# A change to a kernel

A Trainium2 kernel in raw Bass. Each change is traced through the code before it is run; then its result is given, and at the end why.

## The inputs

From the reference program:

~~~python
D_MODEL = 1024
BATCH = 1
SEQ = 512
DEPTH = 1
HEAD_DIM = 64
ROPE_THETA = 10000.0
RMS_EPS = 1e-6
NEG_INF = -1e30
Q_BLOCK = 64
A_HEADS = 8
IDX_HEADS = 8
IDX_DIM = 32
DSA_TOPK_MAX = 256
B_HEADS = 8
B_KV_HEADS = 2
B_GROUP = B_HEADS // B_KV_HEADS
CMP_LEN = 32
CMP_STRIDE = 16
CMP_HIDDEN = 128
SLC_LEN = 64
SLC_TOPN = 16
WINDOW = 512
N_GROUPS = 4
EXPERTS_PER_GROUP = 8
N_EXPERTS = N_GROUPS * EXPERTS_PER_GROUP
TOP_K_INNER = 2
D_EXPERT = 256
MOE_BLOCK = 256
IN_SPLITS = (A_HEADS * HEAD_DIM, HEAD_DIM, HEAD_DIM, IDX_HEADS * IDX_DIM, IDX_DIM, IDX_HEADS,
             B_HEADS * HEAD_DIM, 6 * B_KV_HEADS * HEAD_DIM, 3 * B_HEADS, D_MODEL, D_MODEL)
IN_WIDTH = sum(IN_SPLITS)
SPLIT_POINTS = tuple(int(v) for v in np.cumsum(IN_SPLITS)[:-1])
N_HEADS = 8
QK_NOPE_DIM = 128
QK_ROPE_DIM = 64
V_HEAD_DIM = 128
Q_LORA_RANK = 3 * D_MODEL // 8
KV_LORA_RANK = D_MODEL // 4
Q_BLOCK_2 = 128
CONV_CHANNELS = D_MODEL
CONV_WIDTH = 31
D_FF = 4 * D_MODEL
N_BRANCHES = 2
def setup_inputs(seed=0):
    out = dict(first_inputs(seed))
    for name, value in second_inputs(seed + 1).items():
        if name != "x":
            out[name + "_2"] = value
    for name, value in third_inputs(seed + 2).items():
        if name != "x":
            out[name + "_3"] = value
    return out
def setup_inputs(seed=0):
    import zlib
    import numpy as np
    out = dict(_drawn_inputs(seed))
    spreads = {}
    factors = {'b_group': 8.0, 'fox_bf_3': 4.84}
    for name, (base, spread) in spreads.items():
        noise = np.random.default_rng([zlib.crc32(name.encode()), seed]).standard_normal(out[name].shape)
        drawn = base * np.exp(spread * noise) if base else spread * noise
        out[name] = jnp.asarray(drawn.astype(out[name].dtype))
    for name, factor in factors.items():
        out[name] = (out[name] * factor).astype(out[name].dtype)
    return out
~~~

## The kernel

This version passes the check below. Parts that the changes do not touch are left out, as marked.

~~~python
from collections import deque
from contextlib import ExitStack
import numpy as np
import concourse.bass as bass
from concourse import mybir
ALU = mybir.AluOpType
ACT = mybir.ActivationFunctionType
F32 = mybir.dt.float32
F32R = mybir.dt.float32r
U32 = mybir.dt.uint32
I32 = mybir.dt.int32
AX = mybir.AxisListType.X
P = 128
L = 512
D = 1024
NT = 4
# ... lines 17 to 89 left out
        self.go, self.own, self.ends, self.name = engine, own, ends, name
        self.passed, self.last, self.tile = {}, None, 0
    def wait_ge(self, sem, val):
        if val and self.passed.get(sem, 0) < val:
            self.passed[sem] = val
            self.go.wait_ge(sem, val)
    def inc(self, signal, key=None, by=1):
        signal.n += by
        if key is not None:
            assert signal.at.get(key, signal.n) == signal.n, key
            signal.at[key] = signal.n
        self.last = (signal.sem, signal.n)
        return signal.sem, by
# ... lines 103 to 108 left out
        self.slot, self.pieces, self.before, self.freed, self.also = slot, pieces, before, None, []
class Norm:
    def __init__(self, tag, K, n, acc, ring, root, bank):
        self.tag, self.K, self.n, self.acc, self.ring, self.root, self.bank = tag, K, n, acc, ring, root, bank
    def square(self, k):
        return self.acc if k == 0 else self.ring[(k - 1) % len(self.ring)]
def build(nc, a, out):
    with ExitStack() as ctx:
# ... lines 117 to 124 left out
        KB = 1024
# ... lines 126 to 138 left out
        ps = [ctx.enter_context(nc.psum_tensor(f"ps{i}", [P, 512], F32)) for i in range(8)]
        tm = [sb(f"t{i}", [P, 512]) for i in range(8)]
# ... lines 141 to 144 left out
        eps, r2, eidi = col[:, 0:1], col[:, 4:8], col[:, 8:25].bitcast(I32)
# ... lines 146 to 160 left out
        mm, tp = signal("s_mm"), signal("s_tp")
        ev, hi, own_a = signal("s_ev"), signal("s_hi"), signal("s_act")
        dv, lo, own_v = signal("s_dv"), signal("s_lo"), signal("s_dve")
# ... lines 164 to 177 left out
        ident, ones = C("ident"), C("ones")
        sw64, sw32 = C("swap64"), C("swap32")
        def vcol(name, k):
            return vec[:, VCOL[name] + k:VCOL[name] + k + 1]
# ... lines 182 to 189 left out
        def columns(slot, w, cols, K=8):
# ... lines 191 to 197 left out
            return s, slots[slot][:, 0:K * n].rearrange("p (k n) -> p k n", k=K)
# ... lines 199 to 201 left out
        def tile(s, v, K, ring=(0, 1, 2)):
            b = ring[next_pair[0] % len(ring)]
            next_pair[0] += 1
            tiles.append((s, v, K, b, in_pair.get(b)))
            in_pair[b] = len(tiles) - 1
        def stream(slot, w, cols, K=8, ring=(0, 1, 2)):
            s, v = columns(slot, w, cols, K)
            first = len(tiles)
            for c in range(0, sum(m for _, m in cols), P):
                tile(s, v[:, :, c:min(c + P, v.shape[2])], K, ring)
            slabs[s].freed = (lo, ("lo", len(tiles) - 1))
            return list(range(first, len(tiles)))
        def pair_of(t):
            K, n = tiles[t][2], tiles[t][1].shape[2]
            return [b[:, 0:K * n].rearrange("p (k n) -> p k n", k=K) for b in pair[tiles[t][3]]]
        def act_hi(e, upto):
            while e.tile <= min(upto, e.tile_end):
                t = e.tile
                e.wait_ge(*landed(tiles[t][0]))
                if tiles[t][4] is not None:
                    e.wait_ge(*mm(("tile", tiles[t][4])))
                A_(e).activation(pair_of(t)[0], tiles[t][1], ACT.Copy).then_inc(*e.inc(hi, ("hi", t)))
                e.tile += 1
        def dve_lo(e, upto):
            while e.tile <= min(upto, e.tile_end):
# ... lines 227 to 229 left out
                e.go.tensor_tensor(p[1], tiles[t][1], p[0].bitcast(F32), ALU.subtract).then_inc(*e.inc(lo, ("lo", t)))
# ... lines 231 to 233 left out
        def pe_tile(e, t, bank, src, arrived=None):
            e.wait_ge(*lo(("lo", t)))
            p, K = pair_of(t), tiles[t][2]
            for k in range(K):
                high, low = (s[k] if isinstance(s, list) else s[:, k, :] for s in src[0:2])
                if arrived is not None:
                    e.wait_ge(*arrived(k))
                e.go.matmul(bank, p[0][:, k, :], high, start=k == 0, stop=False)
                e.go.matmul(bank, p[0][:, k, :], low, start=False, stop=False)
                i = e.go.matmul(bank, p[1][:, k, :], high, start=False, stop=k == K - 1)
            i.then_inc(*e.inc(mm, ("tile", t)))
# ... lines 245 to 255 left out
        def turns(e, items, key):
            for dst, src in items:
                k = src.shape[0]
                i = e.go.transpose(dst, src, ident[0:k, 0:k])
            i.then_inc(*e.inc(tp, key))
        def act_square(e, N, k, src):
            if k > len(N.ring):
                e.wait_ge(*dv((N.tag, "add", k - len(N.ring))))
            e.go.activation(N.square(k)[:], src, ACT.Square).then_inc(*e.inc(ev, (N.tag, "sq", k)))
        def dve_fold(e, N, k):
            e.wait_ge(*ev((N.tag, "sq", k)))
            if k > 1:
                e.wait_ge(*dv((N.tag, "add", k - 1)))
            e.go.tensor_tensor(N.acc[:], N.acc[:], N.square(k)[:], ALU.add).then_inc(*e.inc(dv, (N.tag, "add", k)))
        def pe_sum(e, N):
            e.wait_ge(*dv((N.tag, "add", N.K - 1)))
            products_at(e, [(N.bank[:, i:i + 1], N.acc[:, P * i:P * i + P], ones[:, 0:1]) for i in range(NT)], (N.tag, "sum"))
        def act_root(e, N):
            e.wait_ge(*mm((N.tag, "sum")))
            e.wait_ge(*dv("eps"))
            e.go.activation(N.root, N.bank[:, 0:NT], ACT.Sqrt, bias=eps, scale=1.0 / N.n).then_inc(*e.inc(ev, (N.tag, "root")))
        def dve_recip(e, N):
            e.wait_ge(*ev((N.tag, "root")))
            e.go.reciprocal(N.root, N.root).then_inc(*e.inc(dv, (N.tag, "recip")))
        def pe_spread(e, N):
            e.wait_ge(*dv((N.tag, "recip")))
            items = []
            for i in range(NT):
# ... lines 284 to 289 stand in the diff
        c1 = 6.28125
        c2 = float(int((TWO - c1) * 2 ** 21) / 2 ** 21)
        c3 = float(TWO - c1 - c2)
        def dve_angles(e, tag, w, pos, ang, kk):
            o = CCOL["invf"][0]
            e.go.tensor_scalar(ang, pos, con[:, o + w:o + w + 1], None, ALU.mult).then_inc(*e.inc(own_v))
            e.wait_ge(*e.last)
            for j, shift in ((0, 0.25), (1, 0.0)):
# ... lines 298 to 300 left out
                e.go.tensor_scalar(kk, kk, 12582912.0, 12582912.0, ALU.add, ALU.subtract).then_inc(*e.inc(own_v))
# ... lines 302 to 347 left out
        first += [(sB, wB, 128, 64, i, "copy", va[:, i, :]) for i in range(NT)]
# ... lines 349 to 351 left out
        first += [(sD, wD, 384, P, i, "copy", vsl[:, i, :]) for i in range(NT)]
        first += [(sE, wE, 288, P, None, "rope32", ki), (sE, wE, 0, P, None, "rope", kwi)]
        first += [(sE, wE, 128, 160, i, "gates", vwi[:, i, :]) for i in range(NT)]
# ... lines 355 to 365 left out
        def p1_sp(e):
# ... lines 367 to 372 left out
            e.go.dma_start(posi1, bass.AP(tensor=src.tensor, offset=src.offset, ap=[[0, P], [1, 512]])
                           ).then_inc(*e.inc(in_pos, 1, 16))
        def p1_act(e):
            for k in range(8):
                e.wait_ge(*in_x[k // 4]("x"))
                act_square(e, n1, k, x[:, k, :])
# ... lines 379 to 381 left out
            for g in range(NG):
# ... lines 383 to 393 left out
                if kind == "gates":
                    i = first[g][4]
                    e.go.activation(dst, b[:, 0:128], ACT.Copy).then_inc(*e.inc(own_a))
                    e.go.activation(gi[:, i, 24:32], b[:, 152:160], ACT.Copy).then_inc(*e.inc(own_a))
                    e.go.activation(gi[:, i, 0:24], b[:, 128:152], ACT.Sigmoid).then_inc(*e.inc(ev, ("p1", g)))
                elif g < 4 or kind == "both":
                    e.go.activation(dst, b[:, 0:n], ACT.Copy, scale=-0.125).then_inc(*e.inc(ev, ("p1", g)))
                else:
                    e.go.activation(dst, b[:, 0:n], ACT.Copy).then_inc(*e.inc(ev, ("p1", g)))
# ... lines 403 to 410 left out
        def p1_dve(e):
            e.go.memset(eps, 1e-6).then_inc(*e.inc(dv, "eps"))
# ... lines 413 to 490 left out
        def cmp_pe(e):
# ... lines 492 to 503 left out
            for which in range(2):
                e.wait_ge(*ev(("row", which)))
# ... lines 506 to 515 left out
        def cmp_act(e):
            for which in range(2):
                e.wait_ge(*mm(("row", which)))
                e.go.activation(pe_row[0:1, which, :], ps[3 * which][0:1, 0:128], ACT.Copy).then_inc(*e.inc(ev, ("row", which)))
            for which in range(2):
                e.wait_ge(*mm(("col", which)))
                e.go.activation(pe_b[:, which, 0:1], ps[3 * which + 2][:, 0:1], ACT.Copy).then_inc(*e.inc(own_a))
# ... lines 523 to 525 left out
            for which in range(2):
                for g in range(2):
                    e.wait_ge(*mm(("cmp", which, g)))
                    b = ps[6 + g] if which == 0 else ps[g]
                    if which == 0:
                        e.go.activation(kc[:, g, 0:31], b[:, 0:31], ACT.Copy).then_inc(*e.inc(ev, ("cmp", which, g)))
                    else:
                        e.go.activation(vc[0:31, g, :], b[0:31, 0:64], ACT.Copy).then_inc(*e.inc(ev, ("cmp", which, g)))
        class Turns:
# ... lines 535 to 552 left out
            def take(self, e, key, dst, src):
# ... lines 554 to 556 left out
                else:
                    e.go.activation(dst, src, ACT.Copy).then_inc(*e.inc(ev, ("take", key)))
# ... lines 559 to 721 left out
        def att1_act(e):
            e.tile_end = gate_t[15]
            e.wait_ge(*dv(("roped", len(turned_) - 1)))
            for t in range(LAST):
                if t < NU:
# ... lines 727 to 731 left out
                    if kind == "c":
                        e.go.activation(sv_of(t), sv_of(t), ACT.Exp, scale=-1.0).then_inc(*e.inc(ev, ("exp", t)))
# ... lines 734 to 738 left out
                if sc:
# ... lines 740 to 742 left out
                    e.wait_ge(*dv(("acc", k - 1)))
                    e.go.activation(tm[6][:, 0:n], turns1.bank(("sc", k))[:, 0:n], ACT.Relu).then_inc(*e.inc(ev, ("relu", k)))
                if t < 4:
                    for k in (2 * t, 2 * t + 1):
                        e.go.activation(hpE[0][:, k, :], h[:, k, :], ACT.Copy).then_inc(*e.inc(ev, ("hpE", k)))
# ... lines 748 to 750 left out
                if m is not None and s == 4:
# ... lines 752 to 755 left out
                    e.go.activation(gates1[m], ps[7][:], ACT.Copy).then_inc(*e.inc(ev, ("gate", m)))
                    if m + 2 < 16:
                        act_hi(e, gate_t[m + 2])
        def att1_dve(e):
            e.tile_end = gate_t[15]
            side = side0 = sel = None
            for t in range(LAST):
                if t < NU:
# ... lines 764 to 767 left out
                    if kind == "c":
# ... lines 769 to 775 left out
                        e.go.tensor_reduce(M[:, 0:8], sv, AX, ALU.min).then_inc(*e.inc(own_v))
                        e.wait_ge(*e.last)
                        e.go.tensor_tensor(sv, sv, wide(M[:, 0:8], 31), ALU.subtract).then_inc(*e.inc(dv, ("mx2", t)))
# ... lines 779 to 786 left out
                if t < NU and ni < NT:
                    n, acc = P * (ni + 1), work[ni % 2]
                    if st < 8:
# ... lines 790 to 792 left out
                        if st == 0:
                            e.go.tensor_scalar(acc[:, 0:n], tm[6][:, 0:n], wcol, None, ALU.mult).then_inc(*e.inc(dv, ("acc", k)))
                        else:
                            e.wait_ge(*side)
                            e.go.scalar_tensor_tensor(out=acc[:, 0:n], in0=tm[6][:, 0:n], scalar=wcol, in1=acc[:, 0:n],
                                                      op0=ALU.mult, op1=ALU.add).then_inc(*e.inc(dv, ("acc", k)))
                    elif st == 8:
                        e.wait_ge(*side)
                        e.go.tensor_tensor(acc[:, 0:n], acc[:, 0:n], cm(ni), ALU.subtract).then_inc(*e.inc(own_v))
                    else:
                        e.wait_ge(*side)
                        e.go.max(mx8, acc[:, 0:n]).then_inc(*e.inc(own_v))
                        e.wait_ge(*e.last)
                        e.go.match_replace(acc[:, 0:n], mx8, acc[:, 0:n], GONE).then_inc(*e.inc(own_v))
                    side = e.last
                if t < NU and t % PER == 0 and t // PER:
                    i = t // PER
                    n, acc = P * (i + 1), work[i % 2]
                    e.wait_ge(*side0)
                    e.go.tensor_scalar(acc[:, 0:n], acc[:, 0:n], -2e38, FAR, ALU.is_gt, ALU.mult).then_inc(*e.inc(own_v))
                    sel = e.last
                side0 = side
                if 0 <= t - 1 < NU and units1[t - 1][0] == "c":
# ... lines 816 to 819 left out
                    e.go.tensor_reduce(S[:, 0:8], sv, AX, ALU.add).then_inc(*e.inc(dv, ("sum", 4 * i)))
# ... lines 821 to 869 left out
        def merge_pe(e, M, src, then=None):
# ... lines 871 to 876 left out
                pe_tile(e, M.wy[m], ps[3 + m % 3][:], M.parts, (lambda k: dv((M.tag, "low", k))) if m == 0 else None)
                if then is not None:
                    then(m)
        def merge_act(e, M, ready=None, then=None):
            for m in range(8):
                act_hi(e, M.tiles[m] + 2)
                if m == 0:
                    for other, key in M.free:
                        e.wait_ge(*other(key))
                    for k in range(8):
                        e.wait_ge(*M.done(k))
                        e.go.activation(M.parts[0][:, k, :], M.src[:, k, :], ACT.Copy).then_inc(*e.inc(ev, (M.tag, "high", k)))
# ... lines 889 to 898 left out
        def merge_dve(e, M, then=None):
            for m in range(8):
                dve_lo(e, M.tiles[m] + 2)
                if m == 0:
                    for k in range(8):
                        e.wait_ge(*ev((M.tag, "high", k)))
                        e.go.tensor_tensor(M.parts[1][:, k, :], M.src[:, k, :], M.parts[0][:, k, :].bitcast(F32), ALU.subtract
                                           ).then_inc(*e.inc(dv, (M.tag, "low", k)))
# ... lines 907 to 924 left out
        def split_act(e, pairs_, src, tag, arrived=None):
            for k in range(8):
                if arrived is not None:
                    e.wait_ge(*arrived(k))
                e.go.activation(pairs_[0][:, k, :], src[:, k, :], ACT.Copy).then_inc(*e.inc(ev, (tag, k)))
# ... lines 930 to 955 left out
        def mixE_act(e):
            e.tile_end = E_END - 1
            act_hi(e, yE_t[1])
            for w_ in range(2):
                e.wait_ge(*tp(("turn", NT - 1, w_ == 0)))
            for w_ in range(2):
                for k in range(4):
                    e.wait_ge(*turns1.taken(("turn", NT - 1, w_ == 0)))
                    e.go.activation(brE[w_][0][k], brE[w_][2][:, k, :], ACT.Copy).then_inc(*e.inc(ev, ("brE", w_, k)))
# ... lines 965 to 967 left out
            def high(k):
                e.wait_ge(*dv(("mE", k)))
                e.wait_ge(*mm(("tile", gate_t[15])))
                e.go.activation(hpE[0][:, k, :], merged1[:, k, :], ACT.Copy).then_inc(*e.inc(ev, ("hpE2", k)))
# ... lines 972 to 987 left out
        def grown(e, k):
            e.go.activation(h[:, k, :], x[:, k, :], ACT.Copy, scale=vcol("norm_ffn", k)).then_inc(*e.inc(ev, ("h2", k)))
        def mixE_dve(e):
            e.tile_end = E_END - 1
            for w_ in range(2):
                e.wait_ge(*tp(("turn", NT - 1, w_ == 1)))
            def low(k):
                e.wait_ge(*ev(("hpE2", k)))
                e.go.tensor_tensor(hpE[1][:, k, :], merged1[:, k, :], hpE[0][:, k, :].bitcast(F32), ALU.subtract
                                   ).then_inc(*e.inc(dv, ("hpE2", k)))
# ... lines 998 to 1003 left out
            for m in range(8):
# ... lines 1005 to 1007 left out
                e.go.tensor_scalar(lw[:, m, :], lw[:, m, :], vcol("norm_ffn", m), None, ALU.mult).then_inc(*e.inc(dv, ("lw", m)))
# ... lines 1009 to 1027 left out
        def mixE_pe(e):
            for w_ in (False, True):
                e.wait_ge(*turns1.taken(("turn", NT - 1, w_)))
# ... lines 1031 to 1046 left out
        HALF, NMAIN, NB = 64, 16, 24
# ... lines 1048 to 1076 left out
        def route_sp(e):
# ... lines 1078 to 1082 left out
            e.go.dma_start(lb[:, 0:4], bass.AP(tensor=bg.tensor, offset=bg.offset, ap=[[0, P], [1, 4]])).then_inc(*e.inc(in_l, None, 16))
            e.go.dma_start(lb[:, 4:36], bass.AP(tensor=be.tensor, offset=be.offset, ap=[[0, P], [1, 32]])).then_inc(*e.inc(in_l, "l", 16))
# ... lines 1085 to 1089 left out
        def tokens_sp(e):
            e.wait_ge(*dv(("yE", 15)))
            src = a["tokens"]
            e.go.dma_start(tokens, bass.AP(tensor=src.tensor, offset=src.offset, ap=[[0, P], [1, 512]])).then_inc(*e.inc(in_tok, "tok", 16))
        def route_pe(e):
            def row(j):
# ... lines 1096 to 1098 left out
                if j >= 4:
                    e.wait_ge(*ev(("row", *rows_[j - 4])))
# ... lines 1101 to 1120 left out
        def route_act(e):
            e.wait_ge(*mm("logits"))
            e.go.activation(lgT[0:36, :], ps[6][0:36, :], ACT.Copy).then_inc(*e.inc(ev, "lgT"))
            e.wait_ge(*mm(("n2", "sum")))
            e.wait_ge(*dv("eps"))
            e.go.activation(r2, ps[7][:, 0:4], ACT.Sqrt, bias=eps, scale=1.0 / D).then_inc(*e.inc(ev, ("n2", "root")))
            grown(e, 7)
            e.wait_ge(*dv(("n2", "recip")))
            for i in range(NT):
                for c in range(2):
                    e.wait_ge(*tp(("row", i, c)))
                    e.go.activation(rowb[i][:, 512 * c:512 * c + 512], ps[row_nth[i, c] % 4][:], ACT.Copy, scale=r2[:, i:i + 1]
                                    ).then_inc(*e.inc(ev, ("row", i, c)))
                e.wait_ge(*e.last)
                e.go.dma_start(d_h[P * i:P * i + P, :], rowb[i]).then_inc(*e.inc(out_row[i], "row", 16))
            for k in range(2):
                e.wait_ge(*mm(("slots", k)))
                e.go.activation(slot_of[k][:], ps[6 + k][:], ACT.Copy).then_inc(*e.inc(ev, ("slots", k)))
# ... lines 1139 to 1142 left out
            for k in range(2):
                e.wait_ge(*mm(("wrow", k)))
                e.go.activation(weight_of[k][:], ps[4 + k][:], ACT.Copy).then_inc(*e.inc(ev, ("wrow", k)))
        def route_dve(e):
# ... lines 1147 to 1153 left out
            e.wait_ge(*ev(("n2", "root")))
# ... lines 1155 to 1201 left out
            g.tensor_reduce(posf[:, :, 0], ru, AX, ALU.add).then_inc(*e.inc(own_v))
# ... lines 1203 to 1345 left out
        def moe_act(e, b0, b1):
            def turned_x(bb):
                for c in range(2):
                    e.wait_ge(*tp(("x", bb, c)))
                    e.wait_ge(*mm(("gu", bb - 2)))
                    e.go.activation(xgT[bb % 2][:, 4 * c:4 * c + 4, :].rearrange("p a b -> p (a b)"), ps[c][:], ACT.Copy
                                    ).then_inc(*e.inc(ev, ("x", bb, c)))
            def high(bb):
                for c in range(2):
                    e.wait_ge(*mm(("dn", bb, c)))
                    e.wait_ge(*mm(("cb", bb - 1, 7)))
                    e.go.activation(yo_hi[:, 512 * c:512 * c + 512], ps[6 + c][:], ACT.Copy).then_inc(*e.inc(ev, ("y", bb, c)))
            turned_x(b0)
            for bb in range(b0, b1):
# ... lines 1360 to 1363 left out
                e.go.activation(tm[bb % 2][:, 256:512], ps[2][:, 0:256], ACT.Copy).then_inc(*e.inc(ev, ("g", bb)))
# ... lines 1365 to 1369 left out
        def moe_dve(e, b0, b1):
            def low(bb):
                for c in range(2):
                    e.wait_ge(*ev(("y", bb, c)))
                    h_ = slice(512 * c, 512 * c + 512)
                    e.go.tensor_tensor(yo_lo[:, h_], ps[6 + c][:], yo_hi[:, h_].bitcast(F32), ALU.subtract).then_inc(*e.inc(dv, ("y", bb, c)))
# ... lines 1376 to 1387 left out
            for bb in range(b0, b1):
# ... lines 1389 to 1401 left out
                low(bb)
# ... lines 1403 to 1410 left out
        def pos2_sp(e):
            e.wait_ge(*dv(("n2", "recip")))
            src = a["positions_2"]
            e.go.dma_start(posi2, bass.AP(tensor=src.tensor, offset=src.offset, ap=[[0, P], [1, 512]])
# ... lines 1415 to 1424 left out
                    e.go.sem_inc(s.sem, s.n - n)
            e.passed = seen
        n3 = Norm("n3", 8, D, tm[0], tm[1:3], roots[0], ps[6])
        n4 = Norm("n4", 8, D, tm[4], tm[1:3], roots[1], ps[7])
        def back_act(e):
            for k in range(8):
# ... lines 1431 to 1446 stand in the diff
                dve_fold(e, n3, k)
            dve_recip(e, n3)
            dve_row(e, n3)
# ... lines 1450 to 1458 stand in the diff
        room = Room(arena, ARENA)
        cv, oT = room(8, 512), room(8, 512)
        room.top += 4096
        hb2 = [[room(512) for _ in range(4)] for _ in range(2)]
        cq, ckv = room(3, 512), room(2, 512)
        room.top = ARENA - 2 * 542 - 248
# ... lines 1465 to 1467 left out
        hpN = (at("hpb_hi", 64 * KB, [P, 8, 512], F32R), at("hpb_lo", 112 * KB, [P, 8, 512], F32R))
        K0 = len(slabs)
        MOE_END = mm, ("dn", NB - 1, 1)
# ... lines 1471 to 1488 left out
        for s in range(K0, K1):
            if slabs[s].before is None:
# ... lines 1491 to 1502 left out
        def p2_pe(e):
            for d in range(8):
                e.wait_ge(*dv(("xm", NB - 1, d)))
            for g in range(5):
                pe_tile(e, qk_t[g], ps[g][:], hpN, (lambda k: dv(("hpN", k))) if g == 0 else None)
            pe_sum(e, n_q)
            pe_tile(e, qk_t[5], ps[5][0:64, :], hpN)
            pe_sum(e, n_kv)
            e.wait_ge(*ev(("p2", 0)))
            pe_tile(e, fill_t[0], ps[0][:], hpN)
            pe_spread(e, n_q)
            pe_spread(e, n_kv)
            e.wait_ge(*ev(("p2", 5)))
            products(e, ps[4][0:64, :], [(sw64[0:64, 0:64], tm[7][0:64, :])], "swkr")
            for j in range(1, P2_FILL):
                e.wait_ge(*ev(("p2", j)))
                pe_tile(e, fill_t[j], ps[j][:], hpN)
        def p2_act(e):
            e.tile_end = fill_t[15]
            e.wait_ge(*MOE_END[0](MOE_END[1]))
            act_hi(e, qk_t[1])
            norm_split_act(e, hpN, "hpN", (tm[6], tm[7], tm[0]))
            for g in range(6):
                e.wait_ge(*mm(("tile", qk_t[g])))
                if g < 5:
                    N, k = (n_q, g) if g < 3 else (n_kv, g - 3)
                    e.go.activation(qk_dst[g], ps[g][:], ACT.Copy).then_inc(*e.inc(own_a))
                    act_square(e, N, k, ps[g][:])
                    ev.at["p2", g] = ev.at[N.tag, "sq", k]
                else:
                    e.go.activation(qk_dst[g], ps[g][0:64, :], ACT.Copy).then_inc(*e.inc(ev, ("p2", g)))
                act_hi(e, qk_t[0] + g + 2)
                if g == 4:
                    act_root(e, n_q)
            act_root(e, n_kv)
            for j in range(P2_FILL):
                fill_act(e, j)
        def fill_act(e, j):
            if j % 2 == 0:
                e.wait_ge(*mm(("tile", fill_t[j])))
                e.wait_ge(*dv(("fill", j - 1)))
                e.go.activation(sig_of(j)[:], fill_bank(j)[:], ACT.Tanh, scale=0.5).then_inc(*e.inc(ev, ("fill", j)))
# ... lines 1545 to 1656 left out
        def head2_act(e, hh, part):
            qn, qr, kn, vv = hb2[hh % 2]
            last = 4 * (hh - 2) + 3
            for key, dst, src in ((("qn", qn, ps[6][:]), ("qr", tm[7][0:64, :], ps[7][0:64, :])) if part == 0 else
# ... lines 1661 to 1665 left out
                if part == 0:
                    e.go.activation(dst, src, ACT.Copy, scale=-SC2).then_inc(*e.inc(ev, (key, hh)))
                else:
                    e.go.activation(dst, src, ACT.Copy).then_inc(*e.inc(ev, (key, hh)))
# ... lines 1670 to 1722 left out
        def att2_act(e):
            head2_act(e, 0, 0)
            head2_act(e, 0, 1)
            for t in range(STEPS2):
# ... lines 1727 to 1737 left out
                if 0 <= t - 3 < NU2 and units2[t - 3][1] == 0:
                    hh = units2[t - 3][0]
                    e.wait_ge(*mm(("o2", t - 3)))
                    e.go.activation(oT[:, hh, :], ps[4][:], ACT.Copy).then_inc(*e.inc(ev, ("oT", hh)))
# ... lines 1742 to 1747 left out
        def att2_dve(e):
            head2_dve(e, 0)
            for t in range(STEPS2):
                if 0 <= t - 1 < NU2:
# ... lines 1752 to 1756 left out
                    e.go.tensor_scalar(dg[(t - 1) % 2], ident, m[:, 3:4], None, ALU.mult).then_inc(*e.inc(dv, ("dg2", t - 1)))
                if t < NU2:
# ... lines 1759 to 1761 left out
                    e.go.tensor_tensor_reduce(out=b[:, 0:n], in0=b[:, 0:n], in1=cm(i), scale=1.0, scalar=3e38, op0=ALU.add,
# ... lines 1763 to 1769 left out
        def ln_pe(e, m):
# ... lines 1771 to 1776 left out
            if m == 5:
                e.wait_ge(*ev(("vv", 7)))
                pe_sum(e, n_ln)
            if m == 6:
                pe_spread(e, n_ln)
        def ln_act(e, m):
            if m == 4:
                for k in range(8):
                    e.wait_ge(*dv(("cv0", k)))
                    act_square(e, n_ln, k, cv[:, k, :])
            if m == 5:
                act_root(e, n_ln)
            if m == 7:
                for k in range(8):
                    e.wait_ge(*dv(("cvn", k)))
                    e.go.activation(cv[:, k, :], cv[:, k, :], ACT.Silu, bias=vcol("conv_ln_b_2", k)).then_inc(*e.inc(ev, ("cvs", k)))
        def ln_dve(e, m):
            if m < 3:
                conv_dve(e, len(taps2) if m == 2 else 20)
            if m == 4:
# ... lines 1797 to 1800 left out
                for k in range(8):
                    e.go.tensor_tensor(cv[:, k, :], cv[:, k, :], tm[3][:], ALU.subtract).then_inc(*e.inc(dv, ("cv0", k)))
                    if k >= 2:
                        dve_fold(e, n_ln, k - 1)
                dve_fold(e, n_ln, 7)
            if m == 5:
                dve_recip(e, n_ln)
            if m == 6:
                dve_row(e, n_ln)
                scaled(e, n_ln, cv, cv, "conv_ln_g_2", "cvn")
        merged2 = at("merged2", 144 * KB, [P, 8, 512])
        mo = oT
# ... lines 1813 to 1817 left out
        mN.append(Merge("mNb", w2, 3776, a["w_pw2_2"], cv, hiN, at("cv_lo", 80 * KB, [P, 8, 512], F32R), lambda k: ev(("cvs", k)),
                        [(mm, ("tile", mN[0].wy[7]))], merged2, True, rot, "b_pw2_2"))
        oN = [t for c in range(2) for t in stream(next(rot), a["w_out_2"], [(512 * c, 512)])]
        for s in (N_FIRST, N_FIRST + 1):
            slabs[s].also += [(mm, ("qr", 7)), (lo, ("lo", fill_t[15]))]
        N_END = len(tiles)
# ... lines 1824 to 1830 stand in the diff
            split_act(e, hpN, merged2, "hpN2", lambda k: dv(("mNb", "used", k)))
            for m in range(8):
                act_hi(e, oN[m] + 2)
                e.wait_ge(*mm(("tile", oN[m])))
                e.go.activation(mo[:, m, :], ps[m % 3][:], ACT.Copy).then_inc(*e.inc(ev, ("mo", m)))
                e.wait_ge(*e.last)
                act_square(e, n6, m, mo[:, m, :])
# ... lines 1838 to 1846 stand in the diff
                e.go.scalar_tensor_tensor(out=src[:, k, :], in0=src[:, k, :], scalar=vcol(gain, k), in1=N.bank[:], op0=ALU.mult,
# ... lines 1848 to 1858 stand in the diff
                e.go.tensor_tensor(hp[1][:, k, :], bufs[k % len(bufs)][:], hp[0][:, k, :].bitcast(F32), ALU.subtract
                                   ).then_inc(*e.inc(dv, (tag, k)))
            for k in range(8):
                e.wait_ge(*dv((tag, k - len(bufs))))
                e.go.scalar_tensor_tensor(out=bufs[k % len(bufs)][:], in0=x[:, k, :], scalar=vcol(gain, k), in1=N.bank[:], op0=ALU.mult,
                                          op1=ALU.mult).then_inc(*e.inc(dv, (tag, "u", k)))
                if k:
                    low(k - 1)
            low(7)
        def norm_split_act(e, hp, tag, bufs):
            for k in range(8):
# ... lines 1870 to 1876 stand in the diff
            for m in range(8):
# ... lines 1878 to 1884 stand in the diff
                e.wait_ge(*turns2.taken(("t2", u)))
            e.wait_ge(*ev(("oT", 7)))
            e.wait_ge(*filled(15))
            merge_pe(e, mN[0], hpN, lambda m: ln_pe(e, m))
            for m in range(5, 8):
                e.wait_ge(*ev(("mNa", "sig", m)))
                e.wait_ge(*dv(("mNa", "prod", m)))
            merge_pe(e, mN[1], hpN)
            for m in range(8):
                if m < 3:
                    e.wait_ge(*ev(("mNb", "sig", 5 + m)))
                else:
                    e.wait_ge(*ev(("mo", m - 3)))
# ... lines 1898 to 1905 stand in the diff
        f1, f2 = {}, {}
        for c in range(9):
            if c < 8:
                f1[c] = stream(next(rot), a["w_ff1_2"], [(512 * c, 512)])
            if c:
                f2[c - 1] = stream(next(rot), a["w_ff2_2"][512 * c - 512:512 * c, :], [(0, 1024)], K=4)
        F_END = len(tiles)
# ... lines 1913 to 1918 stand in the diff
                if c < 8:
# ... lines 1920 to 1927 stand in the diff
                    for m in range(8):
                        j = 8 * (c - 1) + m
                        if j >= 3:
                            e.wait_ge(*dv(("yF", j - 3)))
# ... lines 1932 to 1945 stand in the diff
            for c in range(9):
                if c < 8:
# ... lines 1948 to 1956 stand in the diff
                if c:
                    for m in range(8):
                        act_hi(e, f2[c - 1][m] + 2)
                        if c == 8:
# ... lines 1961 to 1972 stand in the diff
                e.wait_ge(*ev(("hidF", j)))
                e.go.tensor_tensor(hidp[c % 2][1][:, m, :], tm[j % 3][:], hidp[c % 2][0][:, m, :].bitcast(F32), ALU.subtract
                                   ).then_inc(*e.inc(dv, ("hidF", j)))
            for c in range(9):
                if c < 8:
# ... lines 1978 to 1985 stand in the diff
                if c:
                    for m in range(8):
                        j = 8 * (c - 1) + m
                        dve_lo(e, f2[c - 1][m] + 2)
                        e.wait_ge(*mm(("tile", f2[c - 1][m])))
                        b = ps[3 + j % 3][:]
                        if c == 1:
                            i = e.go.tensor_copy(yF[:, m, :], b)
                        else:
                            e.wait_ge(*dv(("yF", j - 8)))
                            i = e.go.tensor_tensor(yF[:, m, :], yF[:, m, :], b, ALU.add)
                        i.then_inc(*e.inc(dv, ("yF", j)))
# ... lines 1998 to 2004 stand in the diff
        room = Room(at("arena3", 112 * KB, [P, 12288]), 12288)
        y3, Bc = room(8, 512), room(512)
        FOX = room.top
        hb3 = [merged3[:, 0:7, :], room(7, 512)]
        raws = [room(515) for _ in range(2)]
# ... lines 2010 to 2039 left out
        def gates_sp(e):
            e.wait_ge(*mm(("tile", f2[7][7])))
            e.go.dma_start(conv3, a["conv3T"]).then_inc(*e.inc(in_g3, None, 16))
            e.go.dma_start(gb3[0:4, 0:1], a["gate_b3"][0:4, :]).then_inc(*e.inc(in_g3, None, 16))
            e.go.dma_start(gb3[0:12, 1:2], a["gate_b3"][4:16, :]).then_inc(*e.inc(in_g3, "g3", 16))
# ... lines 2045 to 2051 stand in the diff
                    e.wait_ge(*dv(("hp3", k)))
                    e.go.matmul(ps[j][0:m, :], gate_hi[:, k, c0:c0 + m], hp3[0][:, k, :], start=k == 0, stop=False)
                    e.go.matmul(ps[j][0:m, :], gate_hi[:, k, c0:c0 + m], hp3[1][:, k, :], start=False, stop=False)
                    i = e.go.matmul(ps[j][0:m, :], gate_lo[:, k, c0:c0 + m], hp3[0][:, k, :], start=False, stop=k == 7)
                i.then_inc(*e.inc(mm, ("tile", tG) if j else "ig"))
        def gates_pe2(e):
            e.wait_ge(*ev("floor"))
            e.wait_ge(*dv("Am"))
            turns(e, [(ps[0][:, 8 * i + 4 * w_:8 * i + 4 * w_ + 4], src[0:4, P * i:P * i + P])
                      for i in range(NT) for w_, src in enumerate((Am, ig))], "cols")
        def gates_act(e):
            norm_split_act(e, hp3, "hp3", tm[4:7])
            e.tile_end = len(tiles) - 1
# ... lines 2065 to 2069 left out
            e.go.activation(e_[0:12, :], e_[0:12, :], ACT.Exp, scale=-1.0).then_inc(*e.inc(ev, "zexp"))
# ... lines 2071 to 2073 left out
            e.go.activation(ig[0:4, :], ig[0:4, :], ACT.Exp, scale=-1.0).then_inc(*e.inc(ev, "floor"))
        def gates_dve(e):
# ... lines 2076 to 2078 left out
            norm_split_dve(e, n9, "norm_g_3", hp3, "hp3", tm[4:7])
            e.tile_end = len(tiles) - 1
# ... lines 2081 to 2092 left out
            step(g.scalar_tensor_tensor(out=z[0:12, :], in0=z[0:12, :], scalar=0.0, in1=e_[0:12, :], op0=ALU.min, op1=ALU.subtract))
            step(g.memset(z0[0:12, :], 1.0))
            step(g.tensor_tensor_scan(Bc[0:12, :], z0[0:12, :], z[0:12, :], 0.0, ALU.mult, ALU.add))
            step(g.tensor_tensor(aM[0:4, :], ig[0:4, :], Bc[0:4, :], ALU.subtract))
# ... lines 2097 to 2104 left out
        def spread(rows, n, r):
            idc = ident[0:n, r:r + 1]
            return [(bass.AP(tensor=idc.tensor, offset=idc.offset, ap=[idc.ap[0], [0, P]]), rows[0:n, :])]
# ... lines 2108 to 2116 left out
        plan_m, NM = plan3(4, (0, 1, 2, 3, 4, "row", 5, "v0", "v1"), ((0, 1), (2, 3), (4, "row"), (5, "v0")), ("v1",))
# ... lines 2118 to 2146 left out
        def ml_pe(e):
            for t in range(-1, NM):
# ... lines 2149 to 2161 left out
                if 0 <= t - 3 < 16:
# ... lines 2163 to 2167 left out
                    e.wait_ge(*ev(("M", "sq", t - 5)))
# ... lines 2169 to 2206 left out
        def ml_act(e):
            def exp(t):
                if 0 <= t < 16:
# ... lines 2210 to 2212 left out
                    e.go.activation(w[:, 0:n], w[:, 0:n], ACT.Exp, bias=cols3[:, i, hh:hh + 1], scale=-1.0).then_inc(*e.inc(ev, ("M", "e", t)))
# ... lines 2214 to 2217 left out
            for t in range(-1, NM):
                if 0 <= t - 2 < 16:
                    ml_take(e, ("M", "t", t - 2), False)
                if 0 <= t - 3 < 16:
# ... lines 2222 to 2224 left out
                    e.go.activation(b, oM(t - 3), ACT.Square, accum_out=m[:, 4:5]).then_inc(*e.inc(ev, ("M", "sq", t - 3)))
                if 0 <= t - 4 < 16:
                    m = sm[(t - 4) % 12]
                    e.wait_ge(*dv(("M", "ms", t - 4)))
                    e.go.activation(m[:, 6:7], m[:, 5:6], ACT.Sqrt).then_inc(*e.inc(ev, ("M", "rt", t - 4)))
                if 0 <= t - 6 < 16:
                    ml_take(e, ("M", "ot", t - 6), False)
                for q, hh in plan_m[t]:
# ... lines 2233 to 2236 left out
                    if q == "row":
                        e.wait_ge(*mm(("M", "row", hh)))
                        e.wait_ge(*dv(("M", "wt", 4 * hh - 5)))
                        e.go.activation(hb3[hh % 2][:, 6, :], b[:], ACT.Copy).then_inc(*e.inc(ev, ("M", "ev", q, hh)))
# ... lines 2241 to 2243 left out
                    if q < 4:
                        e.wait_ge(*dv("pad3"))
                        e.wait_ge(*dv(("M", "cv", hh, q - 2) if q >= 2 else ("M", "cv", hh - 1, q + 2)))
                        e.go.activation(raws[q % 2][:, 3:515], b[:], ACT.Copy).then_inc(*e.inc(ev, ("M", "ev", q, hh)))
                    else:
                        e.wait_ge(*tp(("M", "v0", hh) if q == 5 else ("M", "v1", hh - 1)))
                        e.go.activation(tm[7][:], b[:], ACT.Copy).then_inc(*e.inc(ev, ("M", "ev", q, hh)))
# ... lines 2251 to 2253 left out
        def ml_dve(e):
            def wt(t):
                if 0 <= t < 16:
                    hh, i = unit3[t]
                    n = P * (i + 1)
                    if i == 3:
                        e.wait_ge(*ev(("M", "ev", "row", hh)))
                    e.wait_ge(*tp(("M", "t", t - 3)))
                    e.go.tensor_tensor(tm[t % 3][:, 0:n], hb3[hh % 2][:, 6, 0:n], cm(i), ALU.add).then_inc(*e.inc(dv, ("M", "wt", t)))
            for t in range(-1, NM):
# ... lines 2264 to 2285 left out
                if 0 <= t - 4 < 16:
                    m = sm[(t - 4) % 12]
                    e.wait_ge(*ev(("M", "sq", t - 4)))
# ... lines 2289 to 2316 left out
        def gz_pe(e):
            for key in SM.keys[-2:]:
                e.wait_ge(*turnsM.taken(key))
            e.wait_ge(*ev(("M", "sq", 15)))
# ... lines 2321 to 2420 left out
        def fox_act(e):
            for t in range(-1, NF):
                if 0 <= t < 32:
# ... lines 2424 to 2426 left out
                    e.go.activation(w[:, 0:n], w[:, 0:n], ACT.Exp, bias=m[:, 0:1], scale=-1.0, accum_out=m[:, 2:3]).then_inc(*e.inc(ev, ("F", "e", t)))
                if 0 <= t - 2 < 32:
                    fox_take(e, ("F", "t", t - 2), False)
                for q, hh in plan_f[t]:
# ... lines 2431 to 2434 left out
                    if q == "row":
                        e.wait_ge(*mm(("F", "row", hh)))
                        e.wait_ge(*dv(("F", "wt", 4 * hh - 5)))
                        e.go.activation(buf[:, 3, :], b[:], ACT.Copy).then_inc(*e.inc(ev, ("F", "ev", q, hh)))
# ... lines 2439 to 2453 left out
        def fox_dve(e):
            def wt(t):
                if 0 <= t < 32:
                    hh, i = unit3[t]
                    n = P * (i + 1)
                    if i == 3:
                        e.wait_ge(*ev(("F", "ev", "row", hh)))
# ... lines 2461 to 2529 left out
        def pool_dve(e):
# ... lines 2531 to 2539 left out
            for g in range(4):
                for m in range(2):
# ... lines 2542 to 2559 left out
                    e.go.tensor_tensor(dd[:, 0:16], sw[:, 0:16], u[:, 0:16], ALU.subtract).then_inc(*e.inc(dv, ("dd", g, m)))
# ... lines 2561 to 2613 left out
        def sp_program(e):
# ... lines 2615 to 2621 left out
            for r in out_row:
                e.wait_ge(*r("row"))
# ... lines 2624 to 2700 left out
        def pool_program(e):
            for r in out_row:
                e.wait_ge(*r("row"))
# ... lines 2704 to 2766 left out
~~~

## The check

Each version is built for the chip and then run in the instruction-level simulator with its race detector on. The run must end, and the outputs must be finite and agree with the reference within bounds. A version can fail by a data race, a semaphore race, a deadlock, NaN or inf, wrong values, a read of memory that it has not written, or a refusal by the build. The simulator fills memory that was never written with NaN and refuses most reads of bytes that still belong to an earlier tile.

## Change 1, to the kernel above

~~~diff
--- before.py
+++ after.py
@@ -284,6 +284,22 @@
                 c = N.root[:, i:i + 1]
                 items.append((N.bank[:, P * i:P * i + P], bass.AP(tensor=c.tensor, offset=c.offset, ap=[c.ap[0], [0, P]]), ident))
             products_at(e, items, (N.tag, "row"))
+        def pe_gram(e, N, k, src):
+            for i in range(NT):
+                s = src[:, P * i:P * i + P]
+                m = e.go.matmul(N.bank[:, P * i:P * i + P], s, s, start=k == 0 and i == 0, stop=k == N.K - 1 and i == NT - 1)
+            m.then_inc(*e.inc(mm, (N.tag, "gram", k)))
+        def dve_diagonal(e, N):
+            def four(v):
+                return v.rearrange("p (i n) -> p i n", i=NT)
+            e.wait_ge(*mm((N.tag, "gram", N.K - 1)))
+            every = bass.AP(tensor=ident.tensor, offset=ident.offset, ap=[ident.ap[0], [0, NT], *ident.ap[1:]])
+            e.go.tensor_tensor(four(N.acc[:]), four(N.bank[:]), every, ALU.mult).then_inc(*e.inc(own_v))
+            e.wait_ge(*e.last)
+            e.go.tensor_reduce(N.root, four(N.acc[:]), AX, ALU.add).then_inc(*e.inc(dv, (N.tag, "sum")))
+        def act_root_of(e, N):
+            e.wait_ge(*dv((N.tag, "sum")))
+            e.go.activation(N.root, N.root, ACT.Sqrt, bias=eps, scale=1.0 / N.n).then_inc(*e.inc(ev, (N.tag, "root")))
         def dve_row(e, N):
             e.wait_ge(*mm((N.tag, "row")))
         TWO = 2 * np.pi
@@ -1431,16 +1447,16 @@
                 e.wait_ge(*dv(("xm", NB - 1, k)))
                 act_square(e, n3, k, x[:, k, :])
             act_root(e, n3)
-            for k in range(8):
-                e.wait_ge(*dv(("x3", k)))
-                act_square(e, n4, k, x[:, k, :])
-            act_root(e, n4)
+            act_root_of(e, n4)
         def back_pe(e):
             for c in range(2):
                 e.wait_ge(*ev(("x", NB - 1, c)))
+                e.wait_ge(*dv(("y", NB - 1, c)))
             pe_sum(e, n3)
             pe_spread(e, n3)
-            pe_sum(e, n4)
+            for k in range(8):
+                e.wait_ge(*dv(("x3", k)))
+                pe_gram(e, n4, k, x[:, k, :])
             pe_spread(e, n4)
         def back_dve(e):
             for k in range(1, 8):
@@ -1450,9 +1466,7 @@
             for k in range(8):
                 e.go.scalar_tensor_tensor(out=x[:, k, :], in0=x[:, k, :], scalar=vcol("norm_final", k), in1=n3.bank[:],
                                           op0=ALU.mult, op1=ALU.mult).then_inc(*e.inc(dv, ("x3", k)))
-                if k >= 2:
-                    dve_fold(e, n4, k - 1)
-            dve_fold(e, n4, 7)
+            dve_diagonal(e, n4)
             dve_recip(e, n4)
             dve_row(e, n4)
         w2 = a["w_in_2"]
@@ -1824,7 +1838,7 @@
         n6 = Norm("n6", 8, D, tm[3], tm[4:6], roots[1], ps[7])
         n7 = Norm("n7", 8, D, tm[0], tm[1:3], roots[0], ps[6])
         def mixN_act(e):
-            e.tile_end = N_END - 1
+            e.tile_end = N_END + 1
             merge_act(e, mN[0], None, lambda m: ln_act(e, m))
             merge_act(e, mN[1])
             e.wait_ge(*mm(("tile", mN[1].tiles[7])))
@@ -1838,9 +1852,9 @@
             act_root(e, n6)
             for m in range(8):
                 e.wait_ge(*dv(("x6", m)))
-                act_square(e, n7, m, x[:, m, :])
-            act_root(e, n7)
-        def add_norm(e, N, src, gain, tag, N2):
+                e.go.activation(hpN[0][:, m, :], x[:, m, :], ACT.Copy, scale=vcol("norm_mlp_pre_2", m)).then_inc(*e.inc(ev, ("hpF", m)))
+            act_root_of(e, n7)
+        def add_norm(e, N, src, gain, tag, then=None):
             dve_recip(e, N)
             dve_row(e, N)
             for k in range(8):
@@ -1848,11 +1862,10 @@
                                           op1=ALU.mult).then_inc(*e.inc(own_v))
                 e.wait_ge(*e.last)
                 e.go.tensor_tensor(x[:, k, :], x[:, k, :], src[:, k, :], ALU.add).then_inc(*e.inc(dv, (tag, k)))
-                if k >= 2:
-                    dve_fold(e, N2, k - 1)
-            dve_fold(e, N2, 7)
-            dve_recip(e, N2)
-            dve_row(e, N2)
+                if k and then is not None:
+                    then(k - 1)
+            if then is not None:
+                then(7)
         def norm_split_dve(e, N, gain, hp, tag, bufs):
             def low(k):
                 e.wait_ge(*ev((tag, k)))
@@ -1870,7 +1883,7 @@
                 e.wait_ge(*dv((tag, "u", k)))
                 e.go.activation(hp[0][:, k, :], bufs[k % len(bufs)][:], ACT.Copy).then_inc(*e.inc(ev, (tag, k)))
         def mixN_dve(e):
-            e.tile_end = N_END - 1
+            e.tile_end = N_END + 1
             merge_dve(e, mN[0], lambda m: ln_dve(e, m))
             merge_dve(e, mN[1])
             split_dve(e, hpN, merged2, "hpN2")
@@ -1878,7 +1891,13 @@
                 dve_lo(e, oN[m] + 2)
                 if m >= 1:
                     dve_fold(e, n6, m)
-            add_norm(e, n6, mo, "norm_mix_post_2", "x6", n7)
+            def low(k):
+                e.wait_ge(*ev(("hpF", k)))
+                e.go.scalar_tensor_tensor(out=hpN[1][:, k, :], in0=x[:, k, :], scalar=vcol("norm_mlp_pre_2", k),
+                                          in1=hpN[0][:, k, :].bitcast(F32), op0=ALU.mult, op1=ALU.subtract).then_inc(*e.inc(dv, ("hpF", k)))
+            add_norm(e, n6, mo, "norm_mix_post_2", "x6", low)
+            dve_diagonal(e, n7)
+            dve_recip(e, n7)
         def mixN_pe(e):
             for u in (NU2 - 2, NU2 - 1):
                 e.wait_ge(*ev(("e2", u)))
@@ -1898,8 +1917,6 @@
                 pe_tile(e, oN[m], ps[m % 3][:], hpN, (lambda k: dv(("hpN2", k))) if m == 0 else None)
             pe_sum(e, n6)
             pe_spread(e, n6)
-            pe_sum(e, n7)
-            pe_spread(e, n7)
         yF = cv
         hidp = [(at(f"hid{j}h", (96 + 32 * j) * KB, [P, 4, 512], F32R), at(f"hid{j}l", (104 + 32 * j) * KB, [P, 4, 512], F32R))
                 for j in range(2)]
@@ -1913,6 +1930,10 @@
         n8 = Norm("n8", 8, D, tm[3], tm[4:6], roots[1], ps[7])
         n9 = Norm("n9", 8, D, tm[0], tm[1:3], roots[0], ps[6])
         def ffn_pe(e):
+            def first_k(k):
+                e.wait_ge(*dv(("x6", k)))
+                pe_gram(e, n7, k, x[:, k, :])
+                return dv(("hpF", k))
             for m in range(5, 8):
                 e.wait_ge(*ev(("mo", m)))
             for c in range(9):
@@ -1920,8 +1941,10 @@
                     for m in range(4):
                         j = 4 * c + m
                         if j >= 3:
-                            e.wait_ge(*ev(("relu2", j - 3)))
-                        pe_tile(e, f1[c][m], ps[j % 3][:], hpN, (lambda k: dv(("hpF", k))) if j == 0 else None)
+                            e.wait_ge(*dv(("relu2", j - 3)))
+                        pe_tile(e, f1[c][m], ps[j % 3][:], hpN, first_k if j == 0 else None)
+                        if j == 1:
+                            pe_spread(e, n7)
                 if c:
                     for k in range(4):
                         e.wait_ge(*dv(("hidF", 4 * c - 4 + k)))
@@ -1932,14 +1955,15 @@
                         pe_tile(e, f2[c - 1][m], ps[3 + j % 3][:], hidp[(c - 1) % 2])
             pe_sum(e, n8)
             pe_spread(e, n8)
-            pe_sum(e, n9)
+            for k in range(8):
+                e.wait_ge(*dv(("x8", k)))
+                pe_gram(e, n9, k, x[:, k, :])
             pe_spread(e, n9)
         def ffn_act(e):
-            norm_split_act(e, hpN, "hpF", tm[4:7])
             e.tile_end = F_END - 1
             def high(j):
                 c, m = j // 4, j % 4
-                e.wait_ge(*dv(("sq", j)))
+                e.wait_ge(*ev(("sq", j)))
                 if c >= 2 and m == 0:
                     e.wait_ge(*mm(("tile", f2[c - 2][7])))
                 e.go.activation(hidp[c % 2][0][:, m, :], tm[j % 3][:], ACT.Copy).then_inc(*e.inc(ev, ("hidF", j)))
@@ -1948,9 +1972,11 @@
                     for m in range(4):
                         j = 4 * c + m
                         act_hi(e, f1[c][m] + 2)
-                        e.wait_ge(*mm(("tile", f1[c][m])))
-                        e.wait_ge(*dv(("hidF", j - 3)))
-                        e.go.activation(tm[j % 3][:], ps[j % 3][:], ACT.Relu).then_inc(*e.inc(ev, ("relu2", j)))
+                        if j == 0:
+                            e.wait_ge(*mm(("n7", "row")))
+                            e.go.activation(tm[7][:], n7.bank[:], ACT.Copy).then_inc(*e.inc(ev, "r7"))
+                        e.wait_ge(*dv(("relu2", j)))
+                        e.go.activation(tm[j % 3][:], tm[j % 3][:], ACT.Square).then_inc(*e.inc(ev, ("sq", j)))
                         if m:
                             high(j - 1)
                     high(4 * c + 3)
@@ -1961,12 +1987,8 @@
                             e.wait_ge(*dv(("yF", 56 + m)))
                             act_square(e, n8, m, yF[:, m, :])
             act_root(e, n8)
-            for m in range(8):
-                e.wait_ge(*dv(("x8", m)))
-                act_square(e, n9, m, x[:, m, :])
-            act_root(e, n9)
+            act_root_of(e, n9)
         def ffn_dve(e):
-            norm_split_dve(e, n7, "norm_mlp_pre_2", hpN, "hpF", tm[4:7])
             e.tile_end = F_END - 1
             def low(j):
                 c, m = j // 4, j % 4
@@ -1978,8 +2000,11 @@
                     for m in range(4):
                         j = 4 * c + m
                         dve_lo(e, f1[c][m] + 2)
-                        e.wait_ge(*ev(("relu2", j)))
-                        e.go.tensor_tensor(tm[j % 3][:], tm[j % 3][:], tm[j % 3][:], ALU.mult).then_inc(*e.inc(dv, ("sq", j)))
+                        e.wait_ge(*mm(("tile", f1[c][m])))
+                        e.wait_ge(*dv(("hidF", j - 3)))
+                        e.wait_ge(*ev("r7"))
+                        e.go.scalar_tensor_tensor(out=tm[j % 3][:], in0=ps[j % 3][:], scalar=0.0, in1=tm[7][:], op0=ALU.max, op1=ALU.mult
+                                                  ).then_inc(*e.inc(dv, ("relu2", j)))
                         if m:
                             low(j - 1)
                     low(4 * c + 3)
@@ -1998,7 +2023,10 @@
                         if c == 8 and m >= 2:
                             dve_fold(e, n8, m - 1)
             dve_fold(e, n8, 7)
-            add_norm(e, n8, yF, "norm_mlp_post_2", "x8", n9)
+            add_norm(e, n8, yF, "norm_mlp_post_2", "x8")
+            dve_diagonal(e, n9)
+            dve_recip(e, n9)
+            dve_row(e, n9)
         w3 = a["w_in_3"]
         hp3 = pair_at("hpc", 64)
         merged3 = at("merged3", 96 * KB, [P, 8, 512])
@@ -2045,7 +2073,7 @@
         def gates_pe(e):
             for m in range(61, 64):
                 e.wait_ge(*dv(("yF", m)))
-            e.wait_ge(*ev(("relu2", 31)))
+            e.wait_ge(*dv(("relu2", 31)))
             e.wait_ge(*lo(("lo", tG)))
             for j, (c0, m) in enumerate(((0, 4), (4, 12))):
                 for k in range(8):
~~~

### Trace

1. The hunks in order.
   - New helpers: `pe_gram` (four 128x128 products in one bank), `dve_diagonal` (bank times ident, then a reduction into `N.root`), `act_root_of`.
   - `back_*`: n4 moves from squares and folds to the gram in ps[7]. PE gains a wait on dv `("y", NB-1, c)`.
   - `mixN_act` and `mixN_dve`: `tile_end` becomes `N_END + 1`. ACT writes `hpN[0]` from x times gain. DVE writes `hpN[1]` through `then`. n7 gets a diagonal and a reciprocal.
   - `mixN_pe`: loses the n7 sum and spread.
   - `ffn_pe`: `first_k` runs the n7 gram in ps[6] inside tile j=0, with the spread after j=1. `relu2` is awaited on dv.
   - `ffn_act`: copies the row to tm[7] (`r7`) and squares. `ffn_dve`: does relu times r7. n9 uses the gram in ps[6].
   - `gates_pe`: awaits dv `relu2` 31.

2. Is the gram's flag pattern right? At k=0, i=0 `start` is true and clears the bits of the whole 2 KiB bank. Columns 128..511 are then written by i=1..3 without start, find clear bits and overwrite. From k=1 on every matmul adds. At k=7, i=3 the group stops. The Trainium skill's PSUM page gives this as the idiom: first_mm only on the first matmul in the bank, with disjoint columns. Output is 4 x 128 = 512 fp32, exactly one bank.

3. Is the diagonal the same number as before? Block i holds x_k^T x_k summed over k. Its element (p,p) is the sum of squares of token 128i+p. `every` is [P, 4, 128] with step 0 over i, so it masks each block. Reducing the last axis gives [P, 4], the layout of `N.bank[:, i:i+1]` from `pe_sum`. The multiply has one PSUM input and one SBUF input, which VectorE may take. The reduce follows a wait on `own_v`. Sqrt scales by 1/n with bias eps, as before. `act_root_of` drops the wait on `dv("eps")`, but `act_root` of n3, n6 or n8 stands before each use on the same engine.

4. back section. Who last used ps[6] and ps[7]? `low(bb)` reads `ps[6 + c]` on DVE and `high` reads it on ACT. The new dv `("y", NB-1, c)` follows ev `y`, so both reads are finished. `pe_gram` for n4 waits on `("x3", k)` per k, and DVE raises it per k without waiting for PE. After k=7 DVE waits on gram 7, writes tm[4], raises `sum`, ACT raises `root`, DVE raises `recip`, PE spreads into ps[7]. The bank read ended before `recip`. No cycle here. The next printed write of x is `x6`, far later and behind the gram wait.

5. The tiles. PE's tile j=0 needs `lo` of tile N_END before DVE enters `ffn_dve`. Does anyone make it? oN[7] = N_END-1. In mixN at m=6 the bound is N_END, at m=7 it is N_END+1, and both fit the new `tile_end`. With three pairs, tile N_END waits for mm of oN[5] and N_END+1 for mm of oN[6]. PE reaches oN[6] after `("mo", 3)`, which ACT raised in trip 3. So f1[0][0] and f1[0][1] are both split before `add_norm`. Their slab's DMA needs its slot free. Its issue code is left out, but its freeing key is a `lo` of an earlier slab's tile.

6. Trip k=0 of `first_k`: PE waits on x6 0, runs four gram matmuls in ps[6], then waits on dv `("hpF", 0)`. DVE: x6 0, x6 1, then `low(0)` waits on ev hpF 0. ACT raises that after x6 0. Middle k=4: `low(4)` follows x6 5. Last: `then(7)` follows the loop and ACT raises hpF 7 after x6 7. No party waits on a later PE event. The gram in ps[6] and the open group in ps[0] are in different banks, so the clear does not touch the partial sum.

7. Does writing hpN overtake the oN reads? ACT waited on `mm(("tile", oN[m]))` up to m=7 before `act_root(e, n6)`, so every read of both halves is complete. DVE writes `hpN[1]` only after ev hpF, which follows those waits. `low` also reads x that DVE itself wrote: ev hpF k came after dv x6 k, so completion is covered. high = round(xg), low = xg - high, with one gain column on both sides.

8. The spread of n7 after j=1. DVE leaves mixN with gram 7, tm[0], root, recip. It needs nothing from PE past tile 0. PE's j=1 needs `lo` N_END+1, already made. The spread then writes ps[6], whose gram was read before recip. ACT: `act_hi` to N_END+2 needs mm of N_END-1, done. Then it waits on `("n7","row")` and copies to tm[7]. DVE: `dve_lo` to N_END+2, mm of tile N_END, `r7`. PE at j=2 needs `lo` N_END+2, which DVE makes before waiting on `r7`. At j=3 PE waits on dv relu2 0, behind r7, and r7 needs only j=1. It closes without a cycle.

9. Steady trips. j=5: DVE waits on mm and dv hidF 2, writes tm[2] from ps[2]. ACT squares tm[2] in place, raises ev `sq` 5, runs `high(4)`. DVE's `low(4)` waits on ev hidF 4. DVE reaches tm[2] again at j=8, after its own hidF 5, which follows ACT's `high(5)`. At the chunk's end `high(4*c+3)` and `low(4*c+3)` pair alike. Last j=31 uses ps[1] and tm[1]. In-place Square after a dv wait is ordered, and `high` waits on ev `sq`, the signal that now carries that key. A stale dv `sq` wait is not left in the printed lines.

10. Does the math hold? Norm root is positive, so max(Wxg, 0) times r equals relu of the normalised product. r7[m, n] = root[n] along tokens, matching token columns in ps. The instruction has one PSUM tensor and one SBUF tensor with immediate 0.0, legal.

11. tm[7] life: last earlier users precede n7 recip on DVE, and ACT writes after the row. In the ffn printed lines n8 uses tm[3], tm[4], tm[5], the hid path tm[0..2]; the gates' splits use tm[4:7], which excludes tm[7]. tm[0] as n7.acc: the reduce ended before `sum`, and the first relu2 write comes after r7. hid buffers at 96 KB and 128 KB do not meet hpN at 64..80 and 112..128 KB.

12. n9: grams wait on x8 k. ps[6]'s last reader is the r7 copy, before every relu2 and thus before x8. The diagonal writes tm[0] after all hidF. `dve_row` still precedes `norm_split_dve(e, n9, ...)`. `gates_pe` writes ps[0] and ps[1], whose last readers are DVE relu2 30 and 31, and it waits on dv relu2 31.

13. Weighing: no fault was found. Remaining doubt lies in the unseen slab DMA issue order and unseen users of the tm buffers. The riskiest new access is PE's gram and first tile inside the x6 chain, which could stall; `e.tile_end = N_END + 1` on both ACT and DVE closes it, and ev hpF orders the hpN writes. The forecast is that this version passes.

Verdict before the run: it passes the check (chance of passing: 85 in 100).

### Result

The version passed the check. It also gave the right result on a Trainium2 chip.

## Why change 1 passed

A near version deadlocked:

~~~text
DeadlockException: Deadlock detected!
simulate(): machine quiescent with 23 timeline(s) still parked — deadlock:
  core 0 I-14781: parked on SemWait { wait: SyncWait { sync_type: semaphore, id: 105, ant_name: Some("s_dv"), wait_mode: sem_ge_imm, wait_value: Some(1097), wait_reg: None }, receive_overhead_ns: 8 }
  core 0 I-19406: parked on SemWait { wait: SyncWait { sync_type: semaphore, id: 100, ant_name: Some("s_mm"), wait_mode: sem_ge_imm, wait_value: Some(860), wait_reg: None }, receive_overhead_ns: 7 }
[cut]
~~~

From that version to this one:

~~~diff
--- before.py
+++ after.py
@@ -1839,5 +1839,5 @@
         n7 = Norm("n7", 8, D, tm[0], tm[1:3], roots[0], ps[6])
         def mixN_act(e):
-            e.tile_end = N_END - 1
+            e.tile_end = N_END + 1
             merge_act(e, mN[0], None, lambda m: ln_act(e, m))
             merge_act(e, mN[1])
@@ -1884,5 +1884,5 @@
                 e.go.activation(hp[0][:, k, :], bufs[k % len(bufs)][:], ACT.Copy).then_inc(*e.inc(ev, (tag, k)))
         def mixN_dve(e):
-            e.tile_end = N_END - 1
+            e.tile_end = N_END + 1
             merge_dve(e, mN[0], lambda m: ln_dve(e, m))
             merge_dve(e, mN[1])
~~~

The place most likely to break is the n7 gram, which now sits inside the first FFN tile. `pe_tile` begins with `e.wait_ge(*lo(("lo", t)))`, and only then does `first_k` issue the grams. The last gram is what `dve_diagonal(e, n7)` awaits, and that call stands in `mixN_dve`, before `ffn_dve`. So DVE must make `lo` of tile N_END before it leaves the `oN` loop, and ACT must make its `hi`.

`e.tile_end = N_END + 1` allows this. Since `oN[7]` is N_END-1, `oN[m] + 2` reaches N_END at m=6 and N_END+1 at m=7. Their pairs need only the products of `oN[5]` and `oN[6]`.

With `N_END - 1`, both loops stop at tile N_END-1. PE then waits for `lo` of N_END, DVE waits for gram 7, and ACT in `act_root_of` waits for `("n7", "sum")`. The message shows parked waits on `s_dv` at 1097 and on `s_mm` at 860. These are likely ACT's and DVE's. PE's wait is not in the part shown. The rule comes from the code: each engine runs its program in order. The kernel before the change kept `N_END - 1` safely, because its n7 sum and spread ran in `mixN_pe` and needed no FFN tile.

The trace in hindsight. Steps 5 and 6 decided it. Step 5 asked who makes `lo` of tile N_END before `ffn_dve`, and step 13 named `e.tile_end = N_END + 1` on both engines, exactly the lines the near version lacks. The tile numbers, pair reuse and the `("mo", 3)` wait recount correctly. Step 5 rested partly on left-out DMA issue code, and step 11's "last earlier users precede n7 recip on DVE" rested on unprinted users of `tm[7]`. The simulator pass settles these for this build; the separate chip run gave the right result.

To carry over. When a statistic's matmuls move into the first tile of the next phase, check that the engines waiting for that statistic have already split that tile, and that their `tile_end` bound lets them do so.
